# A change to a kernel

A Trainium2 kernel in raw Bass. Each change is traced through the code before it is run; then its result is given, and at the end why.

## The inputs

From the reference program:

~~~python
D_MODEL = 1024
BATCH = 1
SEQ = 1024
DEPTH = 1
DEC_BATCH = 8
DEC_SEQ = 4
PAST_LEN = 4096
PAGE_SIZE = 128
D_MIX = D_MODEL
HG_WIDTH = D_MIX // 2
HG_HEADS = 4
HG_DK = HG_WIDTH // HG_HEADS
HG_DV = HG_DK
HG_CHUNK = 64
NSA_WIDTH = D_MIX - HG_WIDTH
NSA_HEADS = 8
NSA_DK = NSA_WIDTH // NSA_HEADS
NSA_KV_HEADS = 2
NSA_GROUP = NSA_HEADS // NSA_KV_HEADS
CMP_STRIDE = 16
CMP_BLOCK = 32
CMP_PARTS = CMP_BLOCK // CMP_STRIDE
CMP_HIDDEN = 4 * NSA_DK
SLC_BLOCK = 64
SLC_TOPK = 16
WINDOW = 512
WIN_QBLOCK = 128
SLC_QBLOCK = 16
N_KV_SLOTS = 4
D_FF = 2816
CONV_W = 3
EPS = 1e-6
COL_KV = N_KV_SLOTS * NSA_KV_HEADS * NSA_DK
COL_WIN = 2 * NSA_KV_HEADS * NSA_DK
COL_GATE = 3 * NSA_HEADS
SPLITS = (HG_WIDTH, HG_WIDTH, HG_WIDTH, HG_WIDTH, NSA_WIDTH, COL_KV, COL_WIN, COL_GATE)
D_IN = 4 * HG_WIDTH + NSA_WIDTH + COL_KV + COL_WIN + COL_GATE
kernel_name = "hgrn2_nsa_convffn_hybrid_step"
_drawn_inputs = setup_inputs
def setup_inputs(seed: int = 0) -> dict:
    key = jax.random.key(seed)
    ks = jax.random.split(key, 24)
    f32 = jnp.float32
    nrm = lambda k, shape, scale=1.0: scale * jax.random.normal(k, shape, f32)
    n_pages = PAST_LEN // PAGE_SIZE
    n_used = DEC_BATCH * n_pages
    n_pool = n_used + n_used // 4
    win_len = min(WINDOW, PAST_LEN)
    page_table = jax.random.permutation(ks[3], n_pool)[:n_used].reshape(DEC_BATCH, n_pages).astype(jnp.int32)
    return {
        "x_prompt": nrm(ks[0], (BATCH, SEQ, D_MODEL)),
        "x_sample": nrm(ks[1], (DEC_BATCH, DEC_SEQ, D_MODEL)),
        "cache_nsa_kv": nrm(ks[2], (DEPTH, n_pool, PAGE_SIZE, N_KV_SLOTS, NSA_KV_HEADS, NSA_DK)),
        "cache_win_kv": nrm(ks[4], (DEPTH, DEC_BATCH, win_len, 2, NSA_KV_HEADS, NSA_DK)),
        "state_hgrn": nrm(ks[5], (DEPTH, DEC_BATCH, HG_HEADS, HG_DK, HG_DV), 0.3),
        "state_ffn_conv": nrm(ks[6], (DEPTH, DEC_BATCH, CONV_W - 1, D_FF)),
        "page_table": page_table,
        "norm1": 1.0 + nrm(ks[7], (DEPTH, D_MODEL), 0.05),
        "w_in": nrm(ks[8], (DEPTH, D_MODEL, D_IN), D_MODEL ** -0.5),
        "hg_lb_logits": nrm(ks[9], (DEPTH + 1, HG_WIDTH)),
        "hg_norm": 1.0 + nrm(ks[10], (DEPTH, HG_WIDTH), 0.05),
        "cmp_pe": nrm(ks[11], (DEPTH, 2, CMP_PARTS, CMP_STRIDE, NSA_DK), 0.5),
        "cmp_w1": nrm(ks[12], (DEPTH, 2, CMP_PARTS, CMP_STRIDE, NSA_DK, CMP_HIDDEN), (CMP_BLOCK * NSA_DK) ** -0.5),
        "cmp_w2": nrm(ks[13], (DEPTH, 2, CMP_HIDDEN, NSA_DK), CMP_HIDDEN ** -0.5),
        "w_out": nrm(ks[14], (DEPTH, D_MIX, D_MODEL), D_MIX ** -0.5),
        "norm2": 1.0 + nrm(ks[15], (DEPTH, D_MODEL), 0.05),
        "w_gate": nrm(ks[16], (DEPTH, D_MODEL, D_FF), D_MODEL ** -0.5),
        "w_val": nrm(ks[17], (DEPTH, D_MODEL, D_FF), D_MODEL ** -0.5),
        "conv_w": nrm(ks[18], (DEPTH, CONV_W, D_FF), CONV_W ** -0.5),
        "conv_b": nrm(ks[19], (DEPTH, D_FF), 0.02),
        "w_down": nrm(ks[20], (DEPTH, D_FF, D_MODEL), D_FF ** -0.5),
        "norm_f": 1.0 + nrm(ks[21], (D_MODEL,), 0.05),
    }
def setup_inputs(seed=0):
    import zlib
    import numpy as np
    out = dict(_drawn_inputs(seed))
    spreads = {}
    factors = {'conv_b': 5.743}
    for name, (base, spread) in spreads.items():
        noise = np.random.default_rng([zlib.crc32(name.encode()), seed]).standard_normal(out[name].shape)
        drawn = base * np.exp(spread * noise) if base else spread * noise
        out[name] = jnp.asarray(drawn.astype(out[name].dtype))
    for name, factor in factors.items():
        out[name] = (out[name] * factor).astype(out[name].dtype)
    return out
~~~

## The kernel

This version passes the check below. Parts that the changes do not touch are left out, as marked.

~~~python
from contextlib import ExitStack
import concourse.bass as bass
from concourse import mybir
F32 = mybir.dt.float32
F32R = mybir.dt.float32r
I32 = mybir.dt.int32
U32 = mybir.dt.uint32
ALU = mybir.AluOpType
ACT = mybir.ActivationFunctionType
AX = mybir.AxisListType
P = 128
D = 1024
KD = D // P
T = 1024
DB, DS = 8, 4
DT = DB * DS
TOK = T + DT
NT = T // P + 1
# ... lines 19 to 26 left out
FF = 2816
QW = D // 4
PW = 352
# ... lines 30 to 39 left out
class Steps:
    def __init__(self, eng, sem, base=0):
        self.eng, self.sem, self.base, self.n = eng, sem, base, 0
    def __call__(self, ins):
        self.n += 1
        ins.then_inc(self.sem, 1)
        self.eng.wait_ge(self.sem, self.base + self.n)
# ... lines 47 to 52 left out
    at = np.arange(P + DT)
# ... lines 54 to 74 left out
def project_in(nc, io, keep, scratch, consts_sb):
# ... lines 76 to 97 left out
    with ExitStack() as ctx:
        sb = lambda name, shape, dt=F32: ctx.enter_context(nc.sbuf_tensor(name, shape, dt))
        sem = lambda name: counted(ctx.enter_context(nc.semaphore(name)), consts_sb["used"][1])
# ... lines 101 to 128 left out
        xt_ready, low_added, w1H_ready = sem("p1_xt_ready"), sem("p1_low_added"), sem("p1_w1H_ready")
# ... lines 130 to 139 left out
        kept = [sem("p1_kept_dve"), sem("p1_kept_act")]
# ... lines 141 to 146 left out
        def rows(t):
            return P if t < NT - 1 else DT
        def evacuate(eng, u, kind, g, a, n0, nw, copy, gate=None, lows=None):
# ... lines 150 to 392 left out
        def _(pe):
# ... lines 394 to 404 left out
            def unit(u):
# ... lines 406 to 411 left out
                if u >= 8:
                    pe.wait_ge(kept[on_act[u - 8]], nth[u - 8])
# ... lines 414 to 438 left out
def prompt_attention(nc, io, keep, scratch, consts_sb):
# ... lines 440 to 442 left out
    NQ = T // P
# ... lines 444 to 490 left out
    with ExitStack() as ctx:
        sb = lambda name, shape, dt=F32: ctx.enter_context(nc.sbuf_tensor("a4_" + name, shape, dt))
        sem = lambda name: ctx.enter_context(nc.semaphore("p4_" + name))
# ... lines 494 to 537 left out
        def _(sp):
# ... lines 539 to 554 left out
            for a in range(NG * NQ):
# ... lines 556 to 563 left out
                if a == NQ + 4:
                    sp.wait_ge(qL_ready, R)
                    for t in range(2):
                        sp.wait_ge(oT_out[t], 16 * (NQ // 2 + 1))
                        rows = slice(t * P, t * P + P)
                        done = consts_sb["soft"][f"p5_front_in{t}"]
                        sp.dma_start(keep["o_front"][:, t, 0:HGW], scratch["o_mix"][rows, 0:HGW]).then_inc(done, 16)
                        sp.dma_start(keep["o_front"][:, t, HGW:D].rearrange("p (k c) -> p k c", k=4),
                                     scratch["o_T"][:, rows].rearrange("(k p) c -> p k c", p=P)).then_inc(done, 16)
                        sp.dma_start(keep["x_front"][:, t], io["x_prompt"][0, rows, :]).then_inc(done, 16)
            for i in range(2):
                sp.wait_ge(oT_out[i], 16 * (NG * NQ // 2))
# ... lines 576 to 661 left out
        def _(dve):
            forget(dve, consts_sb["used"][7])
            for e in range(4):
                dve.wait_ge(kH_ready, e + 1)
                at = (slice(None), e // 2, slice(512 * (e % 2), 512 * (e % 2) + 512))
                nc.vector.scalar_tensor_tensor(KT[1][:, 1][at], pt[e % 3][:].rearrange("p b c -> p (b c)"), SCALE, KT[1][:, 0][at].bitcast(F32),
                                               ALU.mult, ALU.subtract).then_inc(kL_ready, 1)
# ... lines 669 to 680 left out
            def maximum(u, b):
                s = ps[(u.fill0 + b) % 2]
                dve.wait_ge(s_ready, u.fill0 + b + 1)
                if u.kind == CMP:
# ... lines 685 to 688 left out
                    nc.vector.tensor_tensor(Pc[u.g][:, 2 * b:2 * b + 2].rearrange("p r t n -> p (r t) n"), s3,
                                            m.unsqueeze(2).to_broadcast([P, 2 * NQ, CB]), ALU.subtract).then_inc(cs_ready, 1)
# ... lines 691 to 714 left out
            def rest_of(u, k):
# ... lines 716 to 719 left out
                nc.vector.tensor_tensor(lo, src, hi.bitcast(F32), ALU.subtract).then_inc(l_ready, 1)
# ... lines 721 to 748 left out
        def _(pe):
# ... lines 750 to 800 left out
            def values(u, k):
                G = u.group0 + k
                a = u.g * NQ + u.qt
                out = acc[:]
                pe.wait_ge(l_ready, G + 1)
                if u.kind == SLC and k == 0:
                    if a == NQ:
                        pe.wait_ge(vL_ready, 2)
                    if a >= 1:
                        pe.wait_ge(half_ready, a)
                done = u.kind == WND and k == u.groups - 1
                if u.pair and done:
                    nc.tensor.matmul(out, VC[:, 0, u.g, :], PcH[:], start=False, stop=False)
                    last = nc.tensor.matmul(out, VC[:, 0, u.g, :], PcL[:], start=False, stop=True)
                else:
                    v = V2[u.g][:, u.kind - 1, u.blocks[k], :]
                    nc.tensor.matmul(out, v, PTH[:, G % 3, :], start=(u.kind == SLC and k == 0), stop=False)
                    last = nc.tensor.matmul(out, v, PTL[:, G % 3, :], start=False, stop=False)
                last.then_inc(pv_ready, 1)
                if done and not u.pair:
                    nc.tensor.matmul(out, VC[:, 1, u.g, :], PcH[:], start=False, stop=False)
                    nc.tensor.matmul(out, VC[:, 1, u.g, :], PcL[:], start=False, stop=True).then_inc(pv_ready, 1)
# ... lines 823 to 843 left out
def project_out(nc, io, keep, scratch, consts_sb):
    ident, hf = consts_sb["ident"], keep["hf"]
    with ExitStack() as ctx:
        sb = lambda name, shape: ctx.enter_context(nc.sbuf_tensor("a5_" + name, shape, F32))
        sem = lambda name: ctx.enter_context(nc.semaphore("p5_" + name))
# ... lines 849 to 857 left out
        py = [ctx.enter_context(nc.psum_tensor(f"py{i}", [P, 512], F32)) for i in range(4)]
# ... lines 859 to 862 left out
        g2_in, x1_out = sem("g2_in"), [soft["p5_x1_out0"], soft["p5_x1_out1"]]
        o_in = [sem(f"o_in{i}") for i in range(3)]
# ... lines 865 to 871 stand in the diff
        NF = FF // P
        conv = keep["conv_rows"]
# ... lines 874 to 907 left out
        def _(pool):
# ... lines 909 to 916 left out
            for t in range(NT):
                r = rows_of(t)
                pool.wait_ge(x1_ready, 2 * t + 2)
# ... lines 920 to 925 stand in the diff
        def _(act):
# ... lines 927 to 944 left out
            for t in range(NT):
# ... lines 946 to 961 left out
                if t == 5:
                    act.wait_ge(hT_kept, 10)
# ... lines 964 to 974 stand in the diff
            def rest_of_w(k):
                dve.wait_ge(wH_ready, k + 1)
                nc.vector.tensor_tensor(wL5[:, k], w5[k // 4][:, k % 4], wH5[:, k].bitcast(F32), ALU.subtract).then_inc(wL_ready, 1)
            def rest_of_o(t):
                r = rows_of(t)
                for h in range(2):
                    dve.wait_ge(oT_kept, 2 * t + h + 1)
                    low = oL[:, t % 2, 4 * h:4 * h + 4, 0:r] if t < NT - 1 else oH[:, t % 2, 4 * h:4 * h + 4, r:2 * r]
                    nc.vector.tensor_tensor(low, to[h][:, :, 0:r] if h == 0 or t == NT - 1 else o_T(t),
                                            oH[:, t % 2, 4 * h:4 * h + 4, 0:r].bitcast(F32), ALU.subtract).then_inc(oL_ready, 1)
# ... lines 985 to 994 left out
            def keep_hT(t):
                r = rows_of(t)
                for h in range(2):
                    dve.wait_ge(hT_ready, 2 * t + h + 1)
                    for c in range(2):
                        a, b = max(t * P, 528 * c), min(t * P + r, 528 * c + 528)
                        if a < b:
                            last = nc.vector.tensor_tensor(hf[:, c, 4 * h:4 * h + 4, a - 528 * c:b - 528 * c], th[h][:, :, a - t * P:b - t * P],
                                                           g2[:, 4 * h:4 * h + 4].unsqueeze(2).to_broadcast([P, 4, b - a]), ALU.mult)
# ... lines 1004 to 1011 stand in the diff
            for k in range(1, KD):
                rest_of_w(k)
            dve.wait_ge(g2_in, 16)
            for t in range(NT):
# ... lines 1016 to 1029 left out
                norm(t)
                if t >= 1:
# ... lines 1032 to 1046 stand in the diff
                return [(r, oH, wH5, k == 0, False), (r, oH, wL5, False, False), (r, oL, wH5, False, k == KD - 1)]
            if k == 0:
# ... lines 1049 to 1099 left out
M1, M6, M2, M7, M5, M4, M3 = range(7)
def feed_forward(nc, io, keep, scratch, consts_sb):
    ident = consts_sb["ident"]
    NF = FF // P
    HW = TOK // 4
# ... lines 1105 to 1107 left out
    NQ = D // QW
    NGR = NF // 2
    UNITS = NP * NQ
    PIECES = UNITS * NGR
    RING = 4
# ... lines 1113 to 1121 left out
    done_at = {x: n + 1 for n, x in enumerate(order)}
# ... lines 1123 to 1126 left out
    index = {m: n for n, m in enumerate(mats)}
    gate = lambda q: q % 2 == 0
    by_act = [x for x in order if x[1] in (M1, M6, M7) or (x[1] == M4 and gate(x[0]))]
# ... lines 1130 to 1144 stand in the diff
    for q in range(1, LAST, 2):
        pool_order += [(q, r, c) for r in (M2, M5, M3) for c in range(2)]
    pool_order += [(LAST, r, c) for c in range(2) for r in (M2, M5, M3)]
    multiplied_at = {x: n + 1 for n, x in enumerate(pool_order)}
    sums_order = [(q, r) for q in range(NF) for r in (M5, M6, M7, M3)]
    s_at = {x: n + 1 for n, x in enumerate(sums_order)}
    with ExitStack() as ctx:
        sb = lambda name, shape, dt=F32: ctx.enter_context(nc.sbuf_tensor("a6_" + name, shape, dt))
        sem = lambda name: ctx.enter_context(nc.semaphore("p6_" + name))
        U, C, cw = keep["U"], keep["C"], keep["cw"]
        tails = sb("tails", [P, NF, 2 * DB + 2])
        ss, ms, rt = sb("ss", [P, NT, NQ]), sb("ms", [P, NT]), sb("rt", [P, NT])
        with ExitStack() as views:
            view = lambda name, shape, dt=F32: views.enter_context(nc.sbuf_tensor("a6_" + name, shape, dt))
            aH02 = view("aH02", [P, NF, PW], F32R)
            view("behind_aH02", [P, 704])
            with ExitStack() as same:
                aT1 = same.enter_context(nc.sbuf_tensor("a6_aT1", [P, NF, PW], F32))
            aL1 = view("aL1", [P, NF, PW], F32R)
            aH1 = view("aH1", [P, NF, PW], F32R)
            small_tail = view("tail_tok", [2 * DB + 2, FF])
        b0c = sb("b0c", [P, 2, 2, 4, HW], F32R)
# ... lines 1167 to 1173 stand in the diff
        bset.update({(0, M4): b0c[:, 0], (0, M3): b0c[:, 1]})
        bset.update({(1, m): b1[:, m] for m in range(7)})
        BH, BL = (lambda c, m: bset[c, m][:, 0]), (lambda c, m: bset[c, m][:, 1])
        WH, WL = (lambda n: ring[n % SLOTS][:, 0]), (lambda n: ring[n % SLOTS][:, 1])
        aT = [keep["aT02"], aT1, keep["aT02"]]
        aL = [keep["aL02"], aL1, keep["aL02"]]
        aH = [aH02, aH1, aH02]
        wdraw, wdH, wdL = keep["raw"][:].rearrange("p k n -> p (k n)"), keep["wdH"], keep["wdL"]
# ... lines 1182 to 1187 stand in the diff
        w_used, ss_clear = sem("w_used"), sem("ss_clear")
        soft = consts_sb["soft"]
        wu_in = [soft[f"p6_wu_in{a}"] for a in range(2)]
        wd_in = [soft[f"p6_wd_in{i}"] for i in range(RING)]
        front_ready = [sem(f"front_in{j}") for j in range(NGR)]
        a_in = [None, soft["p6_a_in1"], soft["p6_a_in2"]]
# ... lines 1194 to 1204 left out
        def out_bank(q, r, c):
            if r in (M1, M6, M7, M4):
                return bank[(0, 6)[q % 2] + c][:, 0:HW]
            return bank[(2 if r == M2 else 4) + c][:, 0:HW]
        def part_of_w(q, r):
            k, side = {M1: (0, 0), M2: (1, 0), M4: (1, 1), M7: (0, 1), M3: (1, 0)}[r]
# ... lines 1211 to 1213 left out
        def b_source(c, m):
            k, side = {M1: (0, 0), M5: (0, 0), M6: (0, 0), M7: (0, 1), M2: (1, 0), M4: (1, 0), M3: (1, 1)}[m]
            return quarter(c, k, side)
# ... lines 1217 to 1221 left out
        def released(eng, i):
            n, g = i // NGR, i % NGR
            if g < NGR - 1:
                eng.wait_ge(w_used, (NGR - 1) * n + g + 1)
# ... lines 1226 to 1229 left out
        def next_pair(n, g):
            return (n // NQ + 1, NEXT[n % NQ, g]) if n // NQ + 1 < NP and (n % NQ, g) in NEXT else None
        prompt = lambda u, s: u[:, s:s + T]
        sample = lambda u, s: u[:, 2 + T:].rearrange("p (b t) -> p b t", b=DB)[:, :, s:s + DS]
        left = lambda c: slice(2 * HW * c, 2 * HW * c + HW)
        right = lambda c: slice(2 * HW * c + HW, 2 * HW * c + 2 * HW)
        all_split = lambda q: max(index[q, r] for r in range(7)) + 1
        @block.sync
        def _(sp):
# ... lines 1239 to 1245 stand in the diff
                sp.dma_start(raw[q % 2][:], w_up[q % 2][:, :, 2 * P * i:2 * P * i + 2 * P]).then_inc(wu_in[q % 2], 16)
            def pair_out(i, j, c=None):
                q = 2 * i + 1
                e = 1 if c is None else c
                sp.wait_ge(multiplied, multiplied_at[q, M5 if j else M3, e])
                if j:
                    sp.wait_ge(added, added_at[q, M4, e])
                at = slice(0, TOK) if c is None else slice(2 * HW * c, 2 * HW * c + 2 * HW)
                sp.dma_start(scratch["a_T"][2 * i + j][:, at], C[j][:, at]).then_inc(a_out, 16)
            def piece_in(i):
# ... lines 1256 to 1259 left out
                else:
                    sp.wait_ge(wdL_ready, i - RING + 1)
                sp.dma_start(slot(wdraw, i), w[:, 2 * g:2 * g + 2, c * QW:(c + 1) * QW]).then_inc(wd_in[i % RING], 16)
            def front_in(j):
                sp.dma_start(aT[0][:, 2 * j:2 * j + 2], scratch["a_T"][2 * j:2 * j + 2, :, 0:PW].rearrange("f p t -> p f t")).then_inc(front_ready[j], 16)
            raw_in(1)
            for q in range(1, LAST):
                raw_in(q + 1) if q + 1 <= LAST else None
                if q % 2 == 0:
                    pair_out(q // 2 - 1, 0)
                else:
                    pair_out(q // 2, 1)
            for i in range(RING):
                piece_in(i)
            sp.wait_ge(product, done_at[LAST, M7, 0])
# ... lines 1275 to 1288 stand in the diff
                    t0 = 2 * PW + P * i
                    sp.dma_start(io["y_prompt"][0, t0:t0 + P, :], rows_at(2, i)).then_inc(y_out[2], 16)
                else:
                    t0 = 2 * PW + 2 * P
                    sp.dma_start(io["y_prompt"][0, t0:T, :], keep["y_rows0"][0:T - t0, i]).then_inc(y_out[2], 16)
                    sp.dma_start(io["y_sample"].rearrange("b t d -> (b t) d"), keep["y_rows0"][T - t0:T - t0 + DT, i]).then_inc(y_out[2], 16)
            sp.wait_ge(a_out, 16 * (2 * (NGR - 1) + 4))
            sp.wait_ge(y_out[2], 64)
        @block.gpsimd
        def _(pool):
            def weight_sums(q):
                a = lambda r: part_of_w(q, r)
                if q >= 1:
                    pool.wait_ge(wu_in[q % 2], 16 * (q // 2 + 1))
                    pool.wait_ge(L_ready, index[q - 1, M5] + 1)
                    pool.wait_ge(L_ready, index[q - 1, M6] + 1)
                    pool.wait_ge(s_ready, s_at[q - 1, M3])
                else:
                    pool.wait_ge(wu_in[0], 16)
                nc.gpsimd.tensor_tensor(S[:, 0], a(M7), a(M4), ALU.add).then_inc(s_ready, 1)
                pool.wait_ge(s_ready, s_at[q, M5])
                nc.gpsimd.tensor_tensor(S[:, 1], S[:, 0], a(M1), ALU.subtract).then_inc(s_ready, 1)
                pool.wait_ge(s_ready, s_at[q, M6])
                nc.gpsimd.tensor_tensor(a(M7), a(M1), a(M7), ALU.subtract).then_inc(s_ready, 1)
            def fourth_sum(q):
                pool.wait_ge(L_ready, index[q, M2] + 1)
                pool.wait_ge(s_ready, s_at[q, M6])
                nc.gpsimd.tensor_tensor(part_of_w(q, M3), part_of_w(q, M2), S[:, 1], ALU.subtract).then_inc(s_ready, 1)
            def times_gate(q, r, c):
# ... lines 1318 to 1324 stand in the diff
                    pool.dma_start(rows_at(p, i), scratch["x1"][t0:t0 + n, :]).then_inc(x1_in[p], 16)
            def rows_out(p):
                for i, (c0, n) in enumerate(SUBS):
                    t0 = PW * p + c0
# ... lines 1329 to 1338 stand in the diff
                    for c in range(2):
                        times_gate(q - 1, M3, c)
                if not gate(q):
                    for c in range(2):
                        times_gate(q, M2, c)
                fourth_sum(q + 1)
                if not gate(q):
# ... lines 1346 to 1351 left out
            pool.wait_ge(added, len(by_dve))
            pool.wait_ge(multiplied, len(pool_order))
            rows_in(0)
            pool.wait_ge(a_out, 16 * (2 * (NGR - 1) + 4))
# ... lines 1356 to 1360 left out
            pool.wait_ge(d_ready, NQ)
# ... lines 1362 to 1370 left out
        def _(act):
            def high_of_w(n):
# ... lines 1373 to 1375 left out
                if r in (M1, M2, M4):
                    act.wait_ge(wu_in[q % 2], 16 * (q // 2 + 1))
                else:
# ... lines 1379 to 1386 stand in the diff
                    (high_of_w if what == "w" else high_of_b)(*x)
            def keep_product(q, r, c):
                act.wait_ge(product, done_at[q, r, c])
                if r == M4:
# ... lines 1391 to 1406 stand in the diff
            def high_w(i):
                if i < RING:
                    act.wait_ge(product, done_at[LAST, M5, 0])
                else:
                    released(act, i - RING)
                act.wait_ge(wd_in[i % RING], 16 * (i // RING + 1))
                nc.scalar.copy(wd_slot(wdH, i), slot(wdraw, i)).then_inc(wdH_ready, 1)
            def high_a(p, j):
                if p == 0:
# ... lines 1416 to 1422 stand in the diff
                if n == 0:
                    act.wait_ge(a_out, 16 * (2 * (NGR - 1) + 4))
# ... lines 1425 to 1428 left out
            def tail_rows(q):
                act.wait_ge(t_ready, q + 1)
                if q == 0:
                    act.wait_ge(multiplied, len(pool_order))
                n = min(4, NF - 4 * q)
                nc.scalar.copy(small_tail[:, 512 * q:512 * q + P * n], bank[4 + q % 2][0:18, 0:P * n]).then_inc(t_kept, 1)
            def squares(n):
                p, c = n // NQ, n % NQ
# ... lines 1437 to 1442 left out
            def roots(p):
# ... lines 1444 to 1455 stand in the diff
                    if (r, c) == ((M2, 1) if q < LAST else (M7, 0)):
                        gelu(q // 2, 0)
                if q == LAST and c == 1 and r in (M6, M7, M4):
                    j = (M6, M7, M4).index(r)
# ... lines 1460 to 1481 left out
        def _(dve):
            b, step = Steps(dve, b_step), Steps(dve, c_step)
            def low_of_w(n):
                dve.wait_ge(H_ready, n + 1)
# ... lines 1486 to 1501 stand in the diff
                    (low_of_w if what == "w" else low_of_b)(*x)
            def combine(q, r, c):
                dve.wait_ge(product, done_at[q, r, c])
                z = out_bank(q, r, c)
                if r == M4:
                    dve.wait_ge(g_ready, 2 * (q // 2) + 1)
                    nc.vector.tensor_tensor(C[1][:, left(c)], z, C[1][:, left(c)], ALU.mult).then_inc(added, 1)
                    return
# ... lines 1510 to 1524 stand in the diff
                step(nc.vector.tensor_copy(sample(u, 0)[:, :, 0:2], cw[:, f, 4:20].rearrange("p (b t) -> p b t", b=DB)))
                if i == 0:
                    step(nc.vector.memset(u[:, 0:2], 0.0))
                else:
                    dve.wait_ge(a_out, 16 * (2 * (i - 1) + (1 if j else 2)))
                if j:
                    dve.wait_ge(kept, kept_at[q, M4, 1])
                dve.wait_ge(added, added_at[q, M5 if j else M3, 1])
# ... lines 1533 to 1542 left out
                nc.vector.scalar_tensor_tensor(c_s, sample(u, 2), wj(2), c_s, ALU.mult, ALU.add).then_inc(c_ready, 1)
            def low_w(i):
                dve.wait_ge(wdH_ready, i + 1)
                nc.vector.tensor_tensor(wd_slot(wdL, i), slot(wdraw, i), wd_slot(wdH, i).bitcast(F32), ALU.subtract).then_inc(wdL_ready, 1)
            def low_a(p, j):
                dve.wait_ge(aH_ready, NGR * p + j + 1)
                at = slice(2 * j, 2 * j + 2)
                nc.vector.tensor_tensor(aL[p][:, at], aT[p][:, at], aH[p][:, at].bitcast(F32), ALU.subtract).then_inc(aL_ready, 1)
# ... lines 1551 to 1568 left out
            def finish(p, i):
                n = SUBS[i][1]
                if p == 0 and i == 0:
                    dve.wait_ge(nf_in, 16)
# ... lines 1573 to 1584 stand in the diff
                    conv(q // 2, 0)
                if q == LAST and c == 1 and r in (M6, M7, M4):
                    j = (M6, M7, M4).index(r)
# ... lines 1588 to 1592 left out
            for i in range(2, PIECES):
# ... lines 1594 to 1606 left out
                if n >= NQ and n % NQ == 1 and g < 3:
                    finish(n // NQ - 1, g)
# ... lines 1609 to 1613 left out
        @block.tensor
        def _(pe):
# ... lines 1616 to 1623 stand in the diff
                    pe.wait_ge(added, added_at[q - 1, M2, c])
                if r == M5 and q >= 1:
                    pe.wait_ge(added, added_at[q - 1, M3, c])
                if r in (M6, M7, M4):
                    pe.wait_ge(kept, kept_at[q, {M6: M1, M7: M6, M4: M7}[r], c])
                if r == M3:
                    pe.wait_ge(added, added_at[q, M5, c])
# ... lines 1631 to 1654 left out
            for i in range(PIECES):
# ... lines 1656 to 1658 left out
                if c == 0:
                    pe.wait_ge(aL_ready, NGR * p + g + 1)
                if i == 0:
                    pe.wait_ge(kept, kept_at[LAST - 1, M4, 1])
                if i == NGR:
                    pe.wait_ge(added, len(by_dve))
# ... lines 1665 to 1673 left out
                last.then_inc(w_used if g < NGR - 1 else d_ready, 1)
# ... lines 1675 to 1685 left out
def select(nc, io, keep, scratch, consts_sb):
# ... lines 1687 to 1690 left out
    NB = DB // 2
    ROWTOK = 16
    with ExitStack() as ctx:
        sb = lambda name, shape, dt=F32: ctx.enter_context(nc.sbuf_tensor("a5_" + name, shape, dt))
        sem = lambda name: counted(ctx.enter_context(nc.semaphore("p7_" + name)), consts_sb["used"][7])
# ... lines 1696 to 1737 left out
        NQ = T // P
# ... lines 1739 to 1744 left out
        front_in, blocks_front = consts_sb["soft"]["p7_front_in"], consts_sb["soft"]["p7_blocks_in"]
# ... lines 1746 to 1823 left out
        def _(act):
            act.wait_ge(rs_step, 1)
            nc.scalar.activation(rs[:], rs[:], ACT.Sqrt).then_inc(rs_root, 1)
            act.wait_ge(front_in, 48)
# ... lines 1828 to 2040 left out
        def _(pe):
# ... lines 2042 to 2105 left out
            def values(G, i):
                c = 4 * G + i
                pe.wait_ge(v_in[c % 3], 16 * (c // 3 + 1))
                for t in range(4):
                    for h in range(2):
                        n = 2 * (4 * i + t) + h
                        for b in range(NB):
                            r = slice(32 * b, 32 * b + 32)
                            last = nc.tensor.matmul(po[r, 0:P], PT[:, n, r], V[c % 3][:, b, h, t, :], start=(n == 0), stop=False)
                if i == 3:
                    for b in range(NB):
                        r = slice(32 * b, 32 * b + 32)
                        last = nc.tensor.matmul(po[r, 0:P], PnT[:, 0, r], vn[:, NB * G + b, 0, :], start=False, stop=True)
                last.then_inc(pv_ready, 1)
            def side_values(G):
                pe.wait_ge(pw_kept, G + 1)
                rows = [(b, slice(32 * (b % NB), 32 * (b % NB) + 32)) for b in range(NB * G, NB * G + NB)]
# ... lines 2123 to 2184 left out
def compress_and_scan(nc, io, keep, scratch, consts_sb):
# ... lines 2186 to 2195 left out
    with ExitStack() as ctx:
        sb = lambda name, shape, dt=F32: ctx.enter_context(nc.sbuf_tensor("a3_" + name, shape, dt))
        sem = lambda name: counted(ctx.enter_context(nc.semaphore("p3_" + name)), consts_sb["used"][3])
# ... lines 2199 to 2269 left out
        def rows(u):
            return P if u < DB else NCP
        def split(src, u, k, g, a):
            r = rows(u)
            s4 = src.rearrange("p (h a c) -> p h a c", h=2, a=2)[DK * g:DK * g + DK]
            return s4[:, :, a, :] if u < DB else s4[:, 0, a, 0:r]
# ... lines 2276 to 2362 left out
        def _(sp):
# ... lines 2364 to 2386 left out
            def values(j):
                u, i = j // 4, j % 4
                sp.wait_ge(x_in[j % 3], 32 * (j // 3 + 1))
                sp.dma_start(scratch["v_s"][u // 4, i, :, u % 4], X[j % 3][:, :, :, 384:512]).then_inc(v_out[j % 3], 16)
# ... lines 2391 to 2923 left out
def hybrid_step(nc, io):
    with ExitStack() as ctx:
        sb = lambda name, shape: ctx.enter_context(nc.sbuf_tensor(name, shape, F32))
        scratch = {
            "z_tok": nc.dram_tensor("z_tok", [TOK, 1816], F32).ap(),
            "q_T": nc.dram_tensor("q_T", [64, NH, TOK], F32).ap(),
            "x1": nc.dram_tensor("x1", [TOK, D], F32).ap(),
            "o_T": nc.dram_tensor("o_T", [HGW, T], F32).ap(),
            "o_mix": nc.dram_tensor("o_mix", [TOK, D], F32).ap(),
            "s_x": nc.dram_tensor("s_x", [DB, 8, 32, 512], F32).ap(),
            "v_s": nc.dram_tensor("v_s", [2, 4, P, DB // 2, 2, 4, P], F32).ap(),
            "a_T": nc.dram_tensor("a_T", [FF // P, P, TOK], F32).ap(),
            "hq": nc.dram_tensor("hq", [3, HH, P, TOK], F32).ap(),
            "kvc": nc.dram_tensor("kvc", [DB, P, 512], F32).ap(),
# ... lines 2938 to 2944 left out
        consts["soft"] = {n: ctx.enter_context(nc.semaphore(n)) for n in (
# ... lines 2946 to 3009 left out
        with ExitStack() as high:
            at = lambda stack, name, shape, dt=F32: stack.enter_context(nc.sbuf_tensor(name, shape, dt))
            HW = TOK // 4
# ... lines 3013 to 3072 left out
~~~

## The check

Each version is built for the chip and then run in the instruction-level simulator with its race detector on. The run must end, and the outputs must be finite and agree with the reference within bounds. A version can fail by a data race, a semaphore race, a deadlock, NaN or inf, wrong values, a read of memory that it has not written, or a refusal by the build. The simulator fills memory that was never written with NaN and refuses most reads of bytes that still belong to an earlier tile. The race detector takes semaphore waits and drains, with what follows from them, as order. Queue order serves between TensorE's matmuls and transposes, except in the row-tile case below; on another engine it does not order a compute instruction's write after an earlier compute instruction's read, whatever the distance. It also counts as data races, when nothing orders them, two engines on one PSUM bank and 32-partition quadrant, reads included; two matmuls from different row tiles of one tiling mode into one bank and quadrant; and two Pool instructions in which different Q7 cores both read or both write the same 16 partitions, the cores being counted from each operand's start partition. A wait on an engine's compute instruction covers its earlier compute instructions. Most reads of SBUF or PSUM bytes last written under another tensor's name are refused, padding included.

## Change 1, to the kernel above

~~~diff
--- before.py
+++ after.py
@@ -865,7 +865,8 @@
         (oT_ready, oT_kept, y_ready, x1_ready, ss_ready, ms_ready, root_ready, rstd_ready, xs_ready, hT_ready, hT_kept) = (
             sem(n) for n in ("oT_ready", "oT_kept", "y_ready", "x1_ready", "ss_ready", "ms_ready", "root_ready", "rstd_ready",
                              "xs_ready", "hT_ready", "hT_kept"))
-        low_added, bH_ready, b_step = sem("low_added"), sem("bH_ready"), sem("b_step")
+        low_added, bH_ready, bL_ready, t2_ready = sem("low_added"), sem("bH_ready"), sem("bL_ready"), sem("t2_ready")
+        b_sum, t3L_ready = sem("b_sum"), sem("t3L_ready")
         scaled = sem("scaled")
         quarter, BH, BL = keep["quarter"], keep["BH"], keep["BL"]
         rs = keep["hg_ss"]
@@ -920,6 +921,14 @@
                 pool.dma_start(scratch["x1"][t * P:t * P + r, :], x1[0:r, t % 2, :]).then_inc(x1_out[t % 2], 16)
                 if t + 3 < NT:
                     normalize(t + 3)
+                if t == 6:
+                    pool.wait_ge(bL_ready, 1)
+                    nc.gpsimd.tensor_tensor(quarter(0, 0, 0), quarter(0, 0, 1), quarter(0, 0, 0), ALU.subtract).then_inc(b_sum, 1)
+                    pool.wait_ge(b_sum, 1)
+                    nc.gpsimd.tensor_tensor(quarter(0, 0, 1), quarter(0, 1, 1), quarter(0, 0, 1), ALU.subtract).then_inc(b_sum, 1)
+                if t == 7:
+                    pool.wait_ge(bH_ready, 4)
+                    nc.gpsimd.tensor_tensor(BL(0, 3), quarter(0, 0, 1), BH(0, 3).bitcast(F32), ALU.subtract).then_inc(t3L_ready, 1)
             pool.wait_ge(x1_out[0], 16 * 5)
             pool.wait_ge(x1_out[1], 16 * 4)
         @block.scalar
@@ -964,11 +973,12 @@
                     nc.scalar.copy(BH(0, 0), quarter(0, 0, 0)).then_inc(bH_ready, 1)
                     nc.scalar.copy(BH(0, 2), quarter(0, 1, 0)).then_inc(bH_ready, 1)
                 if t == 7:
-                    act.wait_ge(b_step, 4)
+                    act.wait_ge(b_sum, 1)
                     nc.scalar.copy(BH(0, 4), quarter(0, 0, 0)).then_inc(bH_ready, 1)
+                    act.wait_ge(b_sum, 2)
                     nc.scalar.copy(BH(0, 3), quarter(0, 0, 1)).then_inc(bH_ready, 1)
                 if t == 8:
-                    act.wait_ge(b_step, 7)
+                    act.wait_ge(t2_ready, 1)
                     nc.scalar.copy(BH(0, 1), quarter(0, 0, 0)).then_inc(bH_ready, 1)
         @block.vector
         def _(dve):
@@ -1004,8 +1014,7 @@
                     last.then_inc(hT_kept, 1)
             def low_b(n, m, k, side):
                 dve.wait_ge(bH_ready, n)
-                b(nc.vector.tensor_tensor(BL(0, m), quarter(0, k, side), BH(0, m).bitcast(F32), ALU.subtract))
-            b = Steps(dve, b_step)
+                nc.vector.tensor_tensor(BL(0, m), quarter(0, k, side), BH(0, m).bitcast(F32), ALU.subtract).then_inc(bL_ready, 1)
             lows = Steps(dve, low_added)
             rest_of_w(0)
             rest_of_o(0)
@@ -1032,15 +1041,13 @@
                     keep_hT(t - 1)
                 if t == 6:
                     low_b(1, 0, 0, 0)
-                    b(nc.vector.tensor_tensor(quarter(0, 0, 0), quarter(0, 0, 1), quarter(0, 0, 0), ALU.subtract))
-                    b(nc.vector.tensor_tensor(quarter(0, 0, 1), quarter(0, 1, 1), quarter(0, 0, 1), ALU.subtract))
                     low_b(2, 2, 1, 0)
-                if t == 7:
+                if t == 8:
                     low_b(3, 4, 0, 0)
-                    low_b(4, 3, 0, 1)
-                    b(nc.vector.tensor_tensor(quarter(0, 0, 0), quarter(0, 1, 1), quarter(0, 0, 0), ALU.subtract))
+                    dve.wait_ge(bL_ready, 3)
+                    nc.vector.tensor_tensor(quarter(0, 0, 0), quarter(0, 1, 1), quarter(0, 0, 0), ALU.subtract).then_inc(t2_ready, 1)
+            keep_hT(NT - 1)
             low_b(5, 1, 0, 0)
-            keep_hT(NT - 1)
         def products(t, k):
             r = rows_of(t)
             if t < NT - 1:
@@ -1130,15 +1137,20 @@
     by_dve = [x for x in order if x[1] in (M2, M5, M3) or (x[1] == M4 and not gate(x[0]))]
     kept_at = {x: n + 1 for n, x in enumerate(by_act)}
     added_at = {x: n + 1 for n, x in enumerate(by_dve)}
-    head = {None: [("w", 0), ("w", 1), ("b", 0, M3)], (0, M1, 0): [("b", 0, M4), ("w", 2)], (0, M2, 0): [("w", 3), ("w", 4), ("b", 1, M1)],
-            (0, M6, 0): [("w", 5), ("b", 1, M2)], (0, M5, 0): [("b", 1, M5)], (0, M7, 0): [("b", 1, M6)], (0, M4, 0): [("b", 1, M7)],
-            (0, M1, 1): [("b", 1, M4)], (0, M2, 1): [("b", 1, M3)], (0, M6, 1): [("w", 6), ("w", 7)], (0, M5, 1): [("w", 8)],
-            (0, M7, 1): [("w", 9), ("w", 10)], (0, M4, 1): [("w", 11), ("w", 12)]}
-    b_order = [x[1:] for items in head.values() for x in items if x[0] == "b"]
-    b_at = {x: n + 1 for n, x in enumerate(b_order)}
-    def ahead(x):
-        if x is None or x[0] == 0 and x in head:
+    head_act = {None: [("w", 0), ("w", 1), ("b", 0, M3)], (0, M1, 0): [("w", 2), ("w", 3), ("w", 4), ("b", 1, M1)],
+                (0, M6, 0): [("b", 0, M4), ("w", 5), ("b", 1, M3)], (0, M7, 0): [("b", 1, M2), ("b", 1, M5)],
+                (0, M4, 0): [("b", 1, M6), ("b", 1, M7)], (0, M1, 1): [("b", 1, M4)], (0, M6, 1): [("w", 6), ("w", 7)],
+                (0, M5, 1): [("w", 8)], (0, M7, 1): [("w", 9), ("w", 10)], (0, M4, 1): [("w", 11), ("w", 12)]}
+    head_dve = {None: [("w", 0), ("w", 1), ("w", 2), ("w", 3), ("w", 4), ("b", 1, M1), ("b", 0, M4), ("w", 5)],
+                (0, M2, 0): [("b", 1, M2)], (0, M5, 0): [("b", 1, M5)], (0, M4, 0): [("b", 1, M6), ("b", 1, M7), ("b", 1, M4)],
+                (0, M6, 1): [("w", 6), ("w", 7)], (0, M5, 1): [("w", 8)], (0, M7, 1): [("w", 9), ("w", 10)], (0, M4, 1): [("w", 11), ("w", 12)]}
+    bH_at = {x[1:]: n + 1 for n, x in enumerate([x for items in head_act.values() for x in items if x[0] == "b"])}
+    bL_at = {x[1:]: n + 1 for n, x in enumerate([x for items in head_dve.values() for x in items if x[0] == "b"])}
+    def ahead(x, head):
+        if x in head:
             return head[x]
+        if x[0] == 0 and x[1] != M3:
+            return []
         n = index[x[0], x[1]] + SLOTS
         return [("w", n)] if x[2] == 1 and n < len(mats) else []
     pool_order = []
@@ -1167,7 +1179,7 @@
         b1 = sb("b1", [P, 7, 2, 4, HW], F32R)
         ring = keep["ring"] + [sb(f"ring{i}", [P, 2, 4, P], F32R) for i in range(4, SLOTS)]
         S = sb("S", [P, 2, 4, P])
-        mt = sb("mt", [P, 3, 2, HW])
+        mt = sb("mt", [P, 2, 3, 2, HW])
         raw = [keep["raw"], keep["raw1"]]
         quarter = keep["quarter"]
         bset = dict(keep["b"])
@@ -1182,6 +1194,7 @@
         bank = [ctx.enter_context(nc.psum_tensor(f"f{i}", [P, 512], F32)) for i in range(8)]
         product, H_ready, L_ready, bH_ready, bL_ready, b_step = (sem(n) for n in (
             "product", "H_ready", "L_ready", "bH_ready", "bL_ready", "b_step"))
+        pool_sum, poolL_ready = sem("pool_sum"), sem("poolL_ready")
         s_ready, kept, added, multiplied, c_step, c_ready, g_ready, a_out = (sem(n) for n in (
             "s_ready", "kept", "added", "multiplied", "c_step", "c_ready", "g_ready", "a_out"))
         wdH_ready, wdL_ready, aH_ready, aL_ready = (sem(n) for n in ("wdH_ready", "wdL_ready", "aH_ready", "aL_ready"))
@@ -1239,7 +1252,8 @@
             w_up = [io[w][0].rearrange("(k p) n -> p k n", p=P) for w in ("w_gate", "w_val")]
             def raw_in(q):
                 if q == 1:
-                    sp.wait_ge(bL_ready, max(b_at[0, M3], b_at[0, M4]))
+                    sp.wait_ge(bL_ready, bL_at[0, M4])
+                    sp.wait_ge(poolL_ready, 1)
                 else:
                     sp.wait_ge(L_ready, all_split(q - 2))
                 i = q // 2
@@ -1275,14 +1289,15 @@
             sp.wait_ge(a_out, 16 * 2 * (NGR - 1))
             for j in range(NGR - 1):
                 front_in(j)
-            for c in range(2):
-                for j in (1, 0):
-                    pair_out(NGR - 1, j, c)
-                if c == 0:
-                    sp.wait_ge(a_out, 16 * 2 * NGR)
-                    front_in(NGR - 1)
+            for j in (1, 0):
+                pair_out(NGR - 1, j, 0)
+            sp.wait_ge(a_out, 16 * 2 * NGR)
+            front_in(NGR - 1)
             for i in range(RING, PIECES):
                 piece_in(i)
+                if i == RING + 3:
+                    for j in (1, 0):
+                        pair_out(NGR - 1, j, 1)
             for i in range(len(SUBS)):
                 sp.wait_ge(out_ready, 6 + i + 1)
                 if i < 2:
@@ -1318,7 +1333,7 @@
                 j, m, at = {M2: (0, 0, left(c)), M5: (1, 2, right(c)), M3: (0, 1, right(c))}[r]
                 pool.wait_ge(g_ready, 2 * (q // 2) + (1 if j else 2))
                 pool.wait_ge(added, added_at[q, r, c])
-                nc.gpsimd.tensor_tensor(C[j][:, at], C[j][:, at], mt[:, m, c], ALU.mult).then_inc(multiplied, 1)
+                nc.gpsimd.tensor_tensor(C[j][:, at], C[j][:, at], mt[:, q % 2, m, c], ALU.mult).then_inc(multiplied, 1)
             def rows_in(p):
                 for i, (c0, n) in enumerate(SUBS):
                     t0 = PW * p + c0
@@ -1329,10 +1344,27 @@
                     pool.wait_ge(out_ready, 3 * p + i + 1)
                     pool.dma_start(io["y_prompt"][0, t0:t0 + n, :], rows_at(p, i)).then_inc(y_out[p], 16)
             def part_in(p):
-                pool.dma_start(aT[p][:], scratch["a_T"][:, :, PW * p:PW * p + PW].rearrange("f p t -> p f t")).then_inc(a_in[p], 16)
-            for q in range(2):
-                weight_sums(q)
-                fourth_sum(q)
+                for j in range(NGR):
+                    pool.wait_ge(w_used, (6 if p == 1 else NQ * (NGR - 1) + 1) + j)
+                    pool.dma_start(aT[p][:, 2 * j:2 * j + 2], scratch["a_T"][2 * j:2 * j + 2, :, PW * p:PW * p + PW].rearrange("f p t -> p f t")
+                                   ).then_inc(a_in[p], 16)
+            def block_sum(out, x, y):
+                nc.gpsimd.tensor_tensor(out, x, y, ALU.subtract).then_inc(pool_sum, 1)
+            def low_of_last(c):
+                pool.wait_ge(bH_ready, bH_at[c, M3])
+                nc.gpsimd.tensor_tensor(BL(c, M3), b_source(c, M3), BH(c, M3).bitcast(F32), ALU.subtract).then_inc(poolL_ready, 1)
+            weight_sums(0)
+            block_sum(quarter(0, 1, 0), quarter(0, 1, 0), quarter(0, 0, 0))
+            low_of_last(0)
+            fourth_sum(0)
+            pool.wait_ge(b_step, 1)
+            block_sum(quarter(1, 0, 1), quarter(1, 1, 1), quarter(1, 0, 1))
+            pool.wait_ge(b_step, 2)
+            pool.wait_ge(bL_ready, bL_at[1, M2])
+            block_sum(quarter(1, 1, 0), quarter(1, 1, 0), quarter(1, 0, 0))
+            low_of_last(1)
+            weight_sums(1)
+            fourth_sum(1)
             for q in range(1, LAST):
                 weight_sums(q + 1)
                 if q >= 2 and not gate(q - 1):
@@ -1379,8 +1411,10 @@
                     act.wait_ge(s_ready, s_at[q, r])
                 nc.scalar.copy(WH(n), w_source(q, r)).then_inc(H_ready, 1)
             def high_of_b(c, m):
-                if (c, m) in ((0, M4), (1, M5), (1, M6), (1, M7), (1, M4)):
-                    act.wait_ge(b_step, {(0, M4): 1, (1, M5): 2, (1, M7): 3, (1, M6): 4, (1, M4): 5}[c, m])
+                if (c, m) in ((1, M5), (1, M6)):
+                    act.wait_ge(b_step, {M5: 1, M6: 2}[m])
+                if (c, m) in ((0, M4), (1, M7), (1, M4)):
+                    act.wait_ge(pool_sum, {(0, M4): 1, (1, M7): 2, (1, M4): 3}[c, m])
                 nc.scalar.copy(BH(c, m), b_source(c, m)).then_inc(bH_ready, 1)
             def split(items):
                 for what, *x in items:
@@ -1391,16 +1425,17 @@
                     if q >= 2:
                         act.wait_ge(c_ready, q - 1)
                     else:
-                        act.wait_ge(bL_ready, max(b_at[0, M3], b_at[0, M4]))
+                        act.wait_ge(bL_ready, bL_at[0, M4])
+                        act.wait_ge(poolL_ready, 1)
                     nc.scalar.copy(U[1][:, 2 + 2 * HW * c:2 + 2 * HW * c + HW], out_bank(q, r, c)).then_inc(kept, 1)
                     return
                 m, before = {M1: (0, M2), M6: (1, M3), M7: (2, M5)}[r]
-                if q >= 1:
-                    if gate(q - 1):
-                        act.wait_ge(added, added_at[q - 1, before, c])
+                if q >= 2:
+                    if gate(q):
+                        act.wait_ge(added, added_at[q - 2, before, c])
                     else:
-                        act.wait_ge(multiplied, multiplied_at[q - 1, before, c])
-                nc.scalar.copy(mt[:, m, c], out_bank(q, r, c)).then_inc(kept, 1)
+                        act.wait_ge(multiplied, multiplied_at[q - 2, before, c])
+                nc.scalar.copy(mt[:, q % 2, m, c], out_bank(q, r, c)).then_inc(kept, 1)
             def gelu(i, j):
                 act.wait_ge(c_ready, 2 * i + (1 if j else 2))
                 nc.scalar.activation(C[j][:], C[j][:], ACT.Gelu_apprx_tanh).then_inc(g_ready, 1)
@@ -1416,7 +1451,7 @@
                     act.wait_ge(front_ready[j], 16)
                     act.wait_ge(product, done_at[LAST, M3, 0 if j < 6 else 1])
                 else:
-                    act.wait_ge(a_in[p], 16)
+                    act.wait_ge(a_in[p], 16 * NGR)
                 nc.scalar.copy(aH[p][:, 2 * j:2 * j + 2], aT[p][:, 2 * j:2 * j + 2]).then_inc(aH_ready, 1)
             def results(n):
                 act.wait_ge(d_ready, n + 1)
@@ -1444,12 +1479,12 @@
                 act.wait_ge(ms_ready, p + 1)
                 nc.scalar.activation(rt[:, 3 * p:3 * p + 3], ms[:, 3 * p:3 * p + 3], ACT.Sqrt).then_inc(root_ready, 1)
             act.wait_ge(wu_in[0], 16)
-            split(head[None])
+            split(head_act[None])
             for x in order:
                 q, r, c = x
                 if x in kept_at:
                     keep_product(*x)
-                split(ahead(x))
+                split(ahead(x, head_act))
                 if q >= 1 and not gate(q):
                     if (r, c) == ((M1, 1) if q < LAST else (M1, 0)):
                         gelu(q // 2, 1)
@@ -1486,16 +1521,13 @@
                 nc.vector.tensor_tensor(WL(n), w_source(*mats[n]), WH(n).bitcast(F32), ALU.subtract).then_inc(L_ready, 1)
             def low_of_b(c, m):
                 less = lambda out, x, y: b(nc.vector.tensor_tensor(out, x, y, ALU.subtract))
-                if (c, m) == (0, M4):
-                    less(quarter(0, 1, 0), quarter(0, 1, 0), quarter(0, 0, 0))
-                if (c, m) == (1, M4):
-                    less(quarter(1, 1, 0), quarter(1, 1, 0), quarter(1, 0, 0))
-                dve.wait_ge(bH_ready, b_at[c, m])
+                dve.wait_ge(bH_ready, bH_at[c, m])
                 nc.vector.tensor_tensor(BL(c, m), b_source(c, m), BH(c, m).bitcast(F32), ALU.subtract).then_inc(bL_ready, 1)
                 if (c, m) == (1, M1):
+                    dve.wait_ge(bL_ready, bL_at[c, m])
                     less(quarter(1, 0, 0), quarter(1, 0, 1), quarter(1, 0, 0))
-                    less(quarter(1, 0, 1), quarter(1, 1, 1), quarter(1, 0, 1))
                 if (c, m) == (1, M5):
+                    dve.wait_ge(bL_ready, bL_at[c, m])
                     less(quarter(1, 0, 0), quarter(1, 1, 1), quarter(1, 0, 0))
             def split(items):
                 for what, *x in items:
@@ -1510,15 +1542,16 @@
                 m, of, j, at = {M2: (0, M1, 0, left(c)), M5: (2, M7, 1, right(c)), M3: (1, M6, 0, right(c))}[r]
                 dve.wait_ge(kept, kept_at[q, of, c])
                 if not gate(q):
-                    nc.vector.tensor_tensor(mt[:, m, c], z, mt[:, m, c], ALU.add).then_inc(added, 1)
+                    nc.vector.tensor_tensor(mt[:, q % 2, m, c], z, mt[:, q % 2, m, c], ALU.add).then_inc(added, 1)
                     return
                 if q == 0:
-                    dve.wait_ge(bL_ready, max(b_at[0, M3], b_at[0, M4]))
+                    dve.wait_ge(bL_ready, bL_at[0, M4])
+                    dve.wait_ge(poolL_ready, 1)
                 n = min(HW, T - at.start)
-                last = nc.vector.tensor_tensor(U[j][:, 2 + at.start:2 + at.start + n], z[:, 0:n], mt[:, m, c, 0:n], ALU.add)
+                last = nc.vector.tensor_tensor(U[j][:, 2 + at.start:2 + at.start + n], z[:, 0:n], mt[:, q % 2, m, c, 0:n], ALU.add)
                 if n < HW:
                     rows = lambda v: v[:, n:HW].rearrange("p (b t) -> p b t", b=DB)
-                    last = nc.vector.tensor_tensor(sample(U[j], 2), rows(z), rows(mt[:, m, c]), ALU.add)
+                    last = nc.vector.tensor_tensor(sample(U[j], 2), rows(z), rows(mt[:, q % 2, m, c]), ALU.add)
                 last.then_inc(added, 1)
             def conv(i, j):
                 f, q, u = 2 * i + j, 2 * i, U[j]
@@ -1573,12 +1606,12 @@
                 dve.wait_ge(root_step, p + 1)
                 y = rows_at(p, i)
                 nc.vector.scalar_tensor_tensor(y, y, rt[0:n, 3 * p + i:3 * p + i + 1], normf[0:n], ALU.mult, ALU.mult).then_inc(out_ready, 1)
-            split(head[None])
+            split(head_dve[None])
             for x in order:
                 q, r, c = x
                 if x in added_at:
                     combine(*x)
-                split(ahead(x))
+                split(ahead(x, head_dve))
                 if gate(q) and (r, c) == (M4, 1):
                     conv(q // 2, 1)
                 if gate(q) and (r, c) == (M3, 1):
@@ -1616,8 +1649,10 @@
             def one_product(q, r, c):
                 n = index[q, r]
                 pe.wait_ge(L_ready, n + 1)
-                if q == 0 and (c, r) in b_at:
-                    pe.wait_ge(bL_ready, b_at[c, r])
+                if q == 0 and (c, r) in bL_at:
+                    pe.wait_ge(bL_ready, bL_at[c, r])
+                if q == 0 and r == M3:
+                    pe.wait_ge(poolL_ready, c + 1)
                 if r == M1 and q >= 2:
                     pe.wait_ge(*((kept, kept_at[q - 2, M4, c]) if gate(q) else (added, added_at[q - 2, M4, c])))
                 if r == M2 and q >= 1:
~~~

### Trace

1. Hunks in order.
 - project_out: `b_step` gives way to `bL_ready`, `t2_ready`, `b_sum`, `t3L_ready`.
 - Its Pool takes two block sums at t=6 and `BL(0, 3)` at t=7. ACT waits `b_sum`, then `t2_ready`. DVE `low_b` increments `bL_ready`; two items move to t=8, and `keep_hT(NT - 1)` goes before `low_b(5, ...)`.
 - feed_forward: `head` splits into `head_act`/`head_dve`, with `bH_at`/`bL_at`.
 - `mt` doubles to `[P, 2, 3, 2, HW]`, indexed by `q % 2`.
 - `pool_sum` and `poolL_ready` are added; Pool takes block sums and both M3 lows.
 - SP issues the last `pair_out(.., 1)` after `piece_in(RING + 3)`.
 - `part_in` becomes NGR DMAs gated by `w_used`; `high_a` waits `16 * NGR`.
 - PE waits `bL_at` and `poolL_ready`.

2. project_out, t=6. Is `quarter(0,0,0)` still being read when Pool overwrites it? Its readers are ACT's `BH(0, 0)` (`bH_ready` 1) and DVE's `low_b(1, 0, 0, 0)`, which waits for that 1 and then makes `bL_ready` 1. Pool waits `bL_ready` 1. That wait also covers DVE's earlier `keep_hT` writes of `quarter(0,0,1)`. The second sum waits `b_sum` 1 before overwriting what the first read. Closed by those two waits.

3. t=7. ACT copies `BH(0, 4)` after `b_sum` 1 and `BH(0, 3)` after 2, making `bH_ready` 3 and 4. Pool waits 4 before `BL(0, 3)`. On DVE at t=8, `low_b(3, 4, 0, 0)` waits 3, which carries `b_sum` 1. Next comes `dve.wait_ge(bL_ready, 3)`, then the overwrite of `quarter(0,0,0)`. ACT's read of it is covered by 3, and Pool's second sum never touches it. ACT waits `t2_ready` 1, then `bH_ready` 5 admits `low_b(5, ...)`. The arithmetic keeps the old sequence: q01-q00, q11-q01, q11-(q01-q00).

4. Can Pool's new waits block the row loop? At t=6 the x1 DMA and any `normalize(t + 3)` precede the wait; t+3=9 is not below NT, so no normalize is held back. `bL_ready` 1 needs only ACT's t=5 copies. At t=7 Pool waits on ACT, which waits on Pool's finished t=6. No cycle shows.

5. Does anyone wait on `t3L_ready`, or on the last `bL_ready`, before feed_forward's PE reads those bytes? No printed line does. The old block also ended on `keep_hT(NT - 1)` with an unobserved `hT_kept`, and feed_forward reads hf, so the passing version already needs the block boundary to order this. The boundary's lines are left out; no fault is visible here.

6. feed_forward counts. ACT: (0,M3)=1, (1,M1)=2, (0,M4)=3, (1,M3)=4, (1,M2)=5, (1,M5)=6, (1,M6)=7, (1,M7)=8, (1,M4)=9. DVE: (1,M1)=1, (0,M4)=2, (1,M2)=3, (1,M5)=4, (1,M6)=5, (1,M7)=6, (1,M4)=7. Both w lists run 0 to 12 ascending, so `H_ready` and `L_ready` still match indices. With (1,M1,1) yielding index 6+SLOTS and (0,M3,1) index 7+SLOTS, w13 and w14 follow if SLOTS is 7; that definition is left out.

7. Do the heads deadlock? DVE's opening list needs w2 to w4 and (1,M1), which ACT makes after `keep_product(0, M1, 0)`, then (0,M4) and w5 after (0,M6,0). PE reaches M6 with `L_ready` 3 and `kept` for M1, needing no combine. ACT's (0,M4) needs `pool_sum` 1, done right after `weight_sums(0)`. ACT's (1,M5) at (0,M7,0) needs `b_step` 1, from DVE's opening list. DVE's (1,M2) needs `bH_ready` 5 from that ACT stop; PE's M7 needs only kept M6 and `L_ready` 5. DVE then makes `b_step` 2 at (0,M5,0), admitting (1,M6). (1,M4) needs `pool_sum` 3, for which Pool needs `b_step` 2 and `bL_ready` 3, both earlier. PE's (0,M1,1), which ACT awaits before (1,M4), needs `bL_ready` 1. Every edge points backwards.

8. Block sums of half 1. `quarter(1,0,1)` is overwritten after `b_step` 1, the DVE difference that read it. `quarter(1,1,0)` is overwritten after `bL_ready` 3, which covers both M2 reads, and after `b_step` 2, which supplies `quarter(1,0,0)`. DVE's overwrites of `quarter(1,0,0)` follow its own `bL_ready` waits. `BL(1, M3)` reads `quarter(1,1,1)`, unwritten by any sum. PE's `poolL_ready` c+1 matches 1 and 2.

9. U and raw1 writes previously waited on the lows of (0,M3),(0,M4). Now `raw_in(1)`, `keep_product` and `combine` wait both `bL_at[0, M4]` and `poolL_ready` 1, which covers the Pool sum before it too. Could C lie over hf's second half, with conv writing while Pool still reads `quarter(1,1,1)`? The placement in keep is left out. U (8592 B) and raw1 (8192 B) would fit half 0's 16896 B; nothing printed puts C over half 1.

10. `mt`, q=1: a fresh half, no wait. q=2: ACT waits `added_at[0, before]`, the DVE read of that same slot. q=3: `multiplied_at[1, before]`, Pool's read. q=21: q=19. All five accesses use `q % 2`. Closed by the q-2 waits.

11. Space: `mt` grows by 6336 B. Views take 30976+2816+30976+30976+11264 = 107008 B. With SLOTS 7 the overlay is 16896+59136+12288+4096+12672 = 105088 B, so the peak is unchanged. `mt` now reaches further under `small_tail`. `tail_rows` waits `multiplied` in full, which follows the last `added` and so DVE's earlier mt reads.

12. SP move: `a_out` stands at 22 DMAs when `16 * 2 * NGR` is waited, and the last two come later, giving 24. They sit after `piece_in(7)`, which waits `wdL_ready` 4: pieces 0 to 3, loaded already. Pool's and ACT's full `a_out` waits come later. No printed step needed earlier waits on them.

13. `part_in(1)` waits `w_used` 6 to 16: unit 0 g=5 through unit 1 g=5 at ten per unit. aT1 overlies b1, and PE is past all products by then. `part_in(2)` waits 41 to 51, past all of pass 0, so aT02's readers are done. `16 * NGR` is the full total, so shared increments cannot mislead; the Trainium skill's DMA page warns that partial counts do. Could ACT reach `high_a(1, 0)` before unit 1 g=5 and starve PE? NEXT is left out, so this stays a residual risk.

14. Weighing: every new producer but `t3L_ready` and the last `bL_ready` of project_out has a matching wait, and operands are SBUF on Pool, which is legal. The riskiest new access is Pool's overwrite of `quarter(1,1,0)`, closed by `pool.wait_ge(bL_ready, bL_at[1, M2])`. Unseen placement of NEXT and C leaves some doubt about a deadlock or a race. The forecast is that it passes.

Verdict before the run: it passes the check (chance of passing: 75 in 100).

### Result

The version passed the check. It also gave the right result on a Trainium2 chip.

## Why change 1 passed

A near version deadlocked:

~~~text
DeadlockException: Deadlock detected!
simulate(): machine quiescent with 8 timeline(s) still parked — deadlock:
  Core 0: DVE is stuck at I-22734 (TensorTensor, kernel.py:1521): p6_H_ready (Sem175) is 153 and must be >= 154. Everything found on this core that adds to it has run; ACT I-20895 (TensorCopy, kernel.py:1412) is the last in program order.
  Core 0: PE is stuck at I-27386 (EventSemaphore, just before kernel.py:1669): p6_L_ready (Sem174) is 152 and must be >= 153. DVE I-22734 (TensorTensor, kernel.py:1521) would add 1, but DVE is stuck at it.
[cut]
~~~

From that version to this one:

~~~diff
--- before.py
+++ after.py
@@ -1150,5 +1150,5 @@
         if x in head:
             return head[x]
-        if x[0] == 0:
+        if x[0] == 0 and x[1] != M3:
             return []
         n = index[x[0], x[1]] + SLOTS
~~~

The change breaks most easily where the per-step heads stop and the steady rule takes over. `head_act` and `head_dve` carry w0 to w12, and no key in either is an M3 step. Matrices 13 and 14 must therefore come from `n = index[x[0], x[1]] + SLOTS`: 13 at (1, M1, 1), 14 at (0, M3, 1). The guard `if x[0] == 0 and x[1] != M3:` lets that step through. SLOTS is left out, but 6 + 7 = 13 and 7 + 7 = 14 fit both lists.

The near version's `if x[0] == 0:` returned `[]` there, so ACT and DVE both skipped w14. With NF = 22 and seven matrices each there are 154 splits, and the message counts 153. `low_of_w(n)` does `dve.wait_ge(H_ready, n + 1)`. After the skip each wait needed the next matrix's increment, which kept coming until the last one. There DVE sticks at `p6_H_ready` 153 of 154 with every ACT increment spent, and PE sticks at `p6_L_ready` 152 of 153. The rule comes from code and message: a wait on position n + 1 needs every earlier position to increment, or a later increment in place of a skipped one, and the last wait has no later one.

The replaced code kept w14 the same way: only `x in head` returned early, and (0, M3, 1) was not in `head`. The version also gave the right result on the chip; no chip run of the near version is shown.

The trace in hindsight. Step 6 decided it: it saw (0, M3, 1) yield index 7 + SLOTS, so w14. It left this conditional and never named the M3 guard as the riskiest line; step 14 chose Pool's overwrite of `quarter(1,1,0)`.

Step 4, "needs only ACT's t=5 copies", is false: `low_b(1, 0, 0, 0)` also stands behind DVE's `norm(6)` and `keep_hT(5)`. Step 10, "All five accesses", is false: `mt` is indexed by `q % 2` six times, on five lines.

Steps 5, 6, 7, 9 and 13 rest on left-out lines: the block boundary, SLOTS, `order`, the placement of C, and NEXT. The pass settles those doubts for the simulator, and the chip run gave the right result.

To carry over. When a split schedule is rewritten into per-step lists with a steady rule behind them, check for each engine that list and rule together issue every index once, especially the first after the list, because waits on position n + 1 hide a skipped one until the end.
